# A change to a kernel

A Trainium2 kernel in Tile. Each change is traced through the code before it is run; then its result is given, and at the end why.

## The inputs

From the reference program:

~~~python
D_MODEL = 1024
BATCH = 1
SEQ = 1024
DEPTH = 1
GRID_W = 64
D_MIX = D_MODEL
D_CONV = D_MIX // 2
D_ATTN = D_MIX - D_CONV
HEAD_DIM = 64
N_HEADS = D_ATTN // HEAD_DIM
CONV_WIDTH = 31
NA_ROWS = 8
NA_COLS = 16
D_FF = -(-8 * D_MODEL // (3 * 256)) * 256
D_IN = 2 * D_CONV + 3 * D_ATTN
EPS = 1e-6
kernel_name = "hybrid_conformer_conv_neighbourhood_attn_block"
_drawn_inputs = setup_inputs
def setup_inputs(seed: int = 0) -> dict:
    key = jax.random.key(seed)
    ks = jax.random.split(key, 16)
    f32 = jnp.float32
    n = lambda k, shape, s: (jax.random.normal(k, shape, f32) * s).astype(f32)
    return {
        "x": n(ks[0], (BATCH, SEQ, D_MODEL), 1.0),
        "norm1_g": 1.0 + n(ks[1], (DEPTH, D_MODEL), 0.02),
        "w_in": n(ks[2], (DEPTH, D_MODEL, D_IN), D_MODEL ** -0.5),
        "q_norm_g": 1.0 + n(ks[3], (DEPTH, HEAD_DIM), 0.02),
        "k_norm_g": 1.0 + n(ks[4], (DEPTH, HEAD_DIM), 0.02),
        "rpb": n(ks[5], (DEPTH, N_HEADS, 2 * NA_ROWS - 1, 2 * NA_COLS - 1), 0.1),
        "dw_kernel": n(ks[6], (DEPTH, CONV_WIDTH, D_CONV), CONV_WIDTH ** -0.5),
        "dw_bias": n(ks[7], (DEPTH, D_CONV), 0.02),
        "conv_ln_g": 1.0 + n(ks[8], (DEPTH, D_CONV), 0.02),
        "conv_ln_b": n(ks[9], (DEPTH, D_CONV), 0.02),
        "w_out": n(ks[10], (DEPTH, D_MIX, D_MODEL), D_MIX ** -0.5),
        "norm2_g": 1.0 + n(ks[11], (DEPTH, D_MODEL), 0.02),
        "w_gate": n(ks[12], (DEPTH, D_MODEL, D_FF), D_MODEL ** -0.5),
        "w_up": n(ks[13], (DEPTH, D_MODEL, D_FF), D_MODEL ** -0.5),
        "w_down": n(ks[14], (DEPTH, D_FF, D_MODEL), D_FF ** -0.5),
    }
def setup_inputs(seed=0):
    import zlib
    import numpy as np
    out = dict(_drawn_inputs(seed))
    spreads = {}
    factors = {'norm1_g': 5.151,
     'q_norm_g': 8.0,
     'k_norm_g': 8.0,
     'rpb': 5.783,
     'dw_bias': 11.391,
     'conv_ln_g': 19.796,
     'conv_ln_b': 19.197,
     'norm2_g': 4.093}
    for name, (base, spread) in spreads.items():
        noise = np.random.default_rng([zlib.crc32(name.encode()), seed]).standard_normal(out[name].shape)
        drawn = base * np.exp(spread * noise) if base else spread * noise
        out[name] = __import__('jax').numpy.asarray(drawn.astype(out[name].dtype))
    for name, factor in factors.items():
        out[name] = (out[name] * factor).astype(out[name].dtype)
    return out
~~~

## The kernel

This version passes the check below. Parts that the changes do not touch are left out, as marked.

~~~python
import numpy as np
import concourse.bass as bass
import concourse.tile as tile
from concourse import bacc, bass_utils, mybir
F32 = mybir.dt.float32
F32R = mybir.dt.float32r
AF = mybir.ActivationFunctionType
OP = mybir.AluOpType
PSUM = bass.MemoryType.PSUM
P = 128
D = 1024
S = 1024
# ... lines 13 to 64 left out
def build(ctx, tc, a):
# ... lines 66 to 118 left out
    def want(src, name, dst, sub=(pool,)):
        chunks.append((src, name, dst, sub))
    def issue(queue=None):
        if pos[0] < len(chunks):
            src, name, _, _ = chunks[pos[0]]
# ... lines 124 to 131 left out
    def take(n=1, ahead=True):
        for _ in range(n):
# ... lines 134 to 136 left out
            _, _, dst, sub = chunks[i]
# ... lines 138 to 140 left out
            if ahead and pos[0] < i + 4:
# ... lines 142 to 158 left out
    def g_pair(name, into):
        def dst():
            hl = (G(name + "h", F32R), G(name + "l", F32R))
            into.append(hl)
            return hl
        return dst
    def quad(name, into):
        held, n = [], [0]
        def dst():
            if not held:
                held.append(H(name, F32R))
# ... lines 170 to 172 left out
            into.append(hl)
# ... lines 174 to 187 left out
    def wo_dst(d, k0):
        def dst():
            if (d, k0 // 4) == (1, 1):
                if not woq:
                    woq.append(H(f"wo{d}{k0}", F32R))
# ... lines 193 to 207 left out
    FIRST, SECOND, ALL = slice(0, 256), slice(256, 512), slice(0, 512)
# ... lines 209 to 211 left out
    def load_xt(h, kp, sl):
        if (h, kp) not in xr:
            xr[h, kp] = G(f"xt{h}{kp}").rearrange("p (k s) -> p k s", s=512)
        ks = slice(1, 2) if (h, kp, sl) == (0, 0, FIRST) else slice(0, 2)
        nc.sync.dma_start(xr[h, kp][:, ks, sl], a["xt"][h, kp][:, ks, sl])
# ... lines 217 to 241 left out
    for _ in range(9):
# ... lines 243 to 286 left out
    def r_rows(h):
        if not rb:
            rb.append(G("rb"))
# ... lines 290 to 306 left out
    def channel_sum(c):
        if c == 1:
            cs.append(G("cs"))
# ... lines 310 to 316 left out
    def conv_taps():
        for c in range(4):
# ... lines 319 to 329 left out
            for _ in range(2 * len(SIDE)):
# ... lines 331 to 336 left out
    def side_taps():
        for c in range(4):
# ... lines 339 to 342 left out
            aside.append([pa, False])
# ... lines 344 to 358 left out
    def pump(n):
        for _ in range(n):
# ... lines 361 to 397 left out
    TD, TQ = {"m6": 0, "m7": 1, "m5": 2, "m4": 3}, {"P5": 0, "P6": 1, "P7": 2, "P3": 3}
# ... lines 399 to 411 left out
        to, w = [rows_of_(sums_of[n][q], e) for q in (0, what)]
        return to[o:min(o + m, to.shape[0])], w[o:min(o + m, to.shape[0])]
    def first(count=1):
        for n, o in [firsts.pop(0) for _ in range(min(count, len(firsts)))]:
            nc.sync.dma_start(*piece(n, o, 1, 512, 128 if n < 4 else 160))
    def add(count=1):
        for n, o in [adds.pop(0) for _ in range(min(count, len(adds)))]:
# ... lines 419 to 424 left out
    def step(post=None, n_taps=4):
        todo = pend[:]
        pend.clear()
        if post is not None:
            pend.append(post)
# ... lines 430 to 435 left out
    def head_post(n, t, z, lag=7):
        def f(n_taps):
# ... lines 438 to 442 left out
            woven.append(lambda: head_T(n, t, zn))
        return f
    def glu_step(c, h, part, accs, extra=None):
# ... lines 446 to 460 left out
        def val(n_taps):
            if h == 0:
                u.append([G(f"u{c}"), False])
# ... lines 464 to 469 left out
    def bias_tables():
# ... lines 471 to 495 left out
        for ty in (0, 2, 1):
            aside_dma.extend(lambda ty=ty, j=j: run(ty, j) for j in range(16))
            for rh in range(2):
                aside_dma.append(lambda rh=rh, ty=ty: fill2(rh, ty))
# ... lines 500 to 502 left out
    def behind(n=6):
        for _ in range(n):
# ... lines 505 to 575 left out
    glu_step(0, 1, 1, accs, lambda _: r_rows(1))
# ... lines 577 to 648 left out
    def score_mm(i):
# ... lines 650 to 655 left out
        for hh in range(2):
# ... lines 657 to 659 left out
            out.append(s)
# ... lines 661 to 776 left out
    late_ps.append(ctx.enter_context(tc.tile_pool(name="psd", bufs=1, space=PSUM)))
# ... lines 778 to 798 left out
    def proj(m, h, ks, sel=None, every=1):
        out = cols(acc[m, h], sel)
        for n, k in enumerate(ks):
# ... lines 802 to 812 left out
    def conv_dev(h):
        sq = []
        for c in range(4):
            w = of(c, h)
            dve.scalar_tensor_tensor(w, cw["m", h], -1.0 / 512, w, OP.mult, OP.add)
            sq.append(ST(f"sd{h}{c}"))
# ... lines 819 to 857 left out
    def fill(m, *ks):
# ... lines 859 to 862 left out
        proj(m, 0, ks, OUTER)
# ... lines 864 to 996 left out
    ON_POOL = {("S3", 0), ("S3", 3), ("A22", 1), ("S4", 3), ("S1", 2), ("S1", 3), (3, 2), (3, 4),
               (4, 2), (4, 4), (5, 1), (0, "m4"), (0, "m5"), (1, "m6")}
    ON_DVE = {(3, "m3"), (3, "m7"), (2, "m5"), (4, "m3"), (4, "m5"), (4, "m7"), (5, "m5"), (5, "m6")}
    QUAD_DVE = {("m1", 6, "P1"), ("m2", 6, "P1"), ("m2", 8, "P1"), ("m1", 4, "P6"), ("m1", 8, "P6"), ("m2", 8, "P7")}
    TOK_POOL, TOK_DVE = {("m2", 1), ("m2", 3)}, {("m1", 2), ("m2", 2), ("m2", 4)}
# ... lines 1002 to 1012 left out
    ORDER = ("m1", "m6", "m7", "m2", "m5", "m4", "m3")
    ms = [m + h * QF for m in range(QF) for h in range(2)]
    products = [(i, p) for i0 in (0, 2) for p in ("m1", "m2") for i in (i0, i0 + 1)]
    products += [(i, p) for p in ("m7", "m4", "m6", "m5", "m3") for i in range(2)]
    PARTS = {"m1": {-7: ("P1", "P6"), -5: ("P2", "P5", "P7"), -3: ("P3", "P4")},
             "m2": {-1: ("P1", "P6"), 0: ("P2", "P5", "P7"), 2: ("P3", "P4")}}
    FIRST_I = {"m1": 4, "m2": 6}
    parted = lambda i, p: i >= FIRST_I.get(p, FB)
    products += [(i, p) for i in range(2, FB) for p in ORDER if not parted(i, p) and (i > 3 or p not in ("m1", "m2"))]
    starts = {i: products.index((i, "m6")) for i in range(2, FB, 2)}
    parts_at = {}
    for i, n0 in starts.items():
        for m, at_ in PARTS.items():
            for o, g in at_.items() if parted(i, m) else ():
                parts_at.setdefault(n0 + o, []).append((m, i, g))
    LEAD = {"load": 2, "P1": -2, "P6": -2, "P7": -2, "P4": -1}
    EARLY = [(i, p) for i0, ps_ in ((0, ("m1", "m2", "m7", "m4", "m6", "m5")), (2, ("m1", "m2")), (0, ("m3",))) for p in ps_
             for i in (i0, i0 + 1)]
    tasks = [(EARLY.index(ip) if ip in EARLY else n, ip) for n, ip in enumerate(products)]
    for n, gs in parts_at.items():
        for m, i, g in gs:
            tasks += [(n - LEAD[q] - 0.5, (m, i, q)) for q in (("load",) if "P1" in g else ()) + g if q in LEAD]
    tasks.sort(key=lambda w: w[0])
    quad, raw4, sum4 = {}, {}, {}
    def prep_part(m, i, p):
        j, o, sub = (m, i), 512 * (m == "m2"), dve if (m, i, p) in QUAD_DVE else pool
# ... lines 1039 to 1045 left out
        if p == "P1":
            quad[j, 0] = lr(G(f"qa{i}{m}", F32R))
            split(*quad[j, 0], w[:, :512], (sub,))
        elif p == "P6":
# ... lines 1050 to 1056 left out
        elif p == "P7":
# ... lines 1058 to 1065 left out
    def quarter_of(m, q):
        k, c = divmod(q, 2)
        k = 2 * k + HK * (m == "m2")
        return [w[:, k:k + 2, c * 256:c * 256 + 256] for w in h2]
    def tok_sum(m, n):
# ... lines 1071 to 1073 left out
        for k in range(2):
            x11, x12, x21, x22 = [xT[2 * q + k + HK * (m == "m2")][:, e:e + 256] for q in range(2) for e in (0, 256)]
# ... lines 1076 to 1086 left out
    TOK = {17: [(tok_split, "m1", 2)], 18: [(tok_split, "m1", 1)], 19: [(tok_split, "m1", 3)], 21: [(tok_split, "m1", 4)],
           31: [(tok_split, "m2", 3)], 33: [(tok_split, "m2", 1)], 34: [(tok_split, "m2", 2)], 37: [(tok_split, "m2", 4)]}
    def part(m, i, p):
        j = (m, i)
        if p == "P1":
            tmp4[j] = ST(f"qu{i}{m}"), {}
        t, banks = tmp4[j]
        w = {"P1": 0, "P2": 0, "P6": 1, "P5": 1, "P3": 1}.get(p, 2)
        if p in ("P1", "P6", "P7"):
            banks[w] = (tp if w == 2 else mm)(f"q{i}{w}{m}")
        acc = banks[w][:, :256]
        q, h = {"P1": (0, 0), "P2": (0, 1), "P5": (1, 0), "P6": (1, 1), "P7": (2, 0), "P3": (2, 1), "P4": (3, 0)}[p]
        l = [w[:, h * 256:h * 256 + 256] for w in quad[j, q]]
        n = {"P5": 1, "P6": 2, "P7": 3, "P4": 4}.get(p)
        r = tok4[m, n] if n else quarter_of(m, {"P1": 0, "P2": 2, "P3": 3}[p])
        for k in range(2):
            mac(acc, [w[:, k * P:(k + 1) * P] for w in l], [w[:, k] for w in r],
                k == 0 and p in ("P1", "P6", "P7"), k == 1)
        c1, u = t[:, :256], t[:, 256:]
        if p == "P2":
            if m == "m1":
# ... lines 1108 to 1110 left out
        to = gt if m == "m1" else sl
        o = {"P2": lambda: to[i][:, :256], "P3": lambda: to[i][:, 256:512], "P4": lambda: to[i + 1][:, :256],
             "P5": lambda: to[i + 1][:, 256:512], "P7": lambda: to[i + 1][:, 256:512], "P1": lambda: c1,
             "P6": lambda: u}[p]()
        r = gt[i + 1][:, 768:] if m == "m2" else o
        if p in ("P1", "P2"):
            act.copy(o, acc)
        else:
            dve.tensor_tensor(r if p == "P5" else o, acc, {"P4": u, "P7": r}.get(p, c1), OP.add)
        if m == "m2" and p in ("P3", "P4"):
            b = i + (p == "P4")
            dve.tensor_tensor(sl[b], sl[b], gt[b][:, :512], OP.add)
            act.activation(sl[b], sl[b], AF.Silu)
    def prep(n=1, upto=None):
        while tasks and (n > 0 if upto is None else tasks[0][0] <= upto):
# ... lines 1126 to 1131 left out
            if i > 3 and p == "m6":
                add()
            if i > 1 and p in ("m6", "m7"):
                t_sums(i, (1, 2) if p == "m6" else (3, 4))
            b = {"m1": (0, 0), "m2": (0, 1), "m3": (1, 1)}.get(p)
            m = {"m5": 0, "m6": 1, "m7": 2, "m4": 3}.get(p)
            src = lr(raw_gu[i, b[0]])[b[1]] if b else lr(tsum[i, m // 2])[m % 2]
            if i < 4 and p in ("m1", "m2"):
                top[i, p] = lr(tq_slot(("tqb", "tqc")[i // 2], i % 2 + 2 * (p == "m2"), F32R))
# ... lines 1141 to 1144 left out
            if p == ("m7" if i in (2, 3) or parted(i, "m2") else "m2"):
                load_gu(i + 2, 0)
            if p == "m3":
# ... lines 1148 to 1186 left out
    for kb, at_ in enumerate(((2, 0), (2, 3), (2, 6), (3, 1), (3, 4), (3, 7), (4, 3), (4, 7))):
        beside.setdefault(at_, []).append(lambda kb=kb: h2_one(kb))
    for m, h in units:
        part_ = CONV if (m, h) in acc else ATTN + CONV
        for n in range(KB):
            woven.append(lambda fs=beside.get((m if h else m - KB, n), ()): [f() for f in fs])
# ... lines 1193 to 1204 left out
            first(2)
        if h == 1 and m in (1, 2, 3, 4, 5, 6):
            prep(2)
    sop["A11"], sop["A12"] = ([[w[:, o + k] for k in range(HK)] for w in h2] for o in (0, HK))
    sd = dr.tile([QF, P, 7 * 512], F32, name="sd")
    LEFT = {"m1": "A11", "m2": "A12", "m3": "S4", "m4": "A22", "m5": "S1", "m6": "S2", "m7": "S3"}
    gt, bank, sl, u2, late = {}, {}, {}, {}, []
    def product(i, p):
        w = {"m1": "A", "m2": "A", "m7": "D", "m4": "D"}.get(p, "B")
        alone = p == "m2" and parted(i, "m1")
        first = p in ("m1", "m6", "m7") or alone
        if alone:
            if i % 2 == 0:
                pair_sl[0] = cx(f"A{i}"), cx(f"A{i + 1}")
            bank[i, w] = pair_sl[0][i % 2]
        elif first:
            bank[i, w] = (tp if w == "D" and i > 1 else mm)(f"{w}{i}")
        acc, (th, tl), s = bank[i, w], top.pop((i, p)), sop[LEFT[p]]
        for k in range(HK):
            mac(acc, [q[:, k * P:(k + 1) * P] for q in (th, tl)], [s[h][k] for h in range(2)],
                k == 0 and first, k == HK - 1)
            weave()
        return acc
    def gate2(i, acc):
        dve.tensor_tensor(acc, acc, u2[i], OP.add)
        act.activation(acc, acc, AF.Silu)
    def up2(i, r, acc):
        dve.tensor_tensor(r, acc, r, OP.mult)
        keep(i, 1, r)
    def evac(i, p, acc):
        if p == "m1":
            gt[i] = G(f"g{i}")
        l, r = lr(gt[i])
        if p == "m1":
            act.copy(l, acc)
        elif p == "m6":
            u2[i] = ST(f"u2{i}")
            dve.tensor_tensor(u2[i], acc, l, OP.add)
            if i < 2:
                gate2(i, bank[i, "D"])
        elif p == "m2":
            sl[i] = ST(f"sl{i}") if i < 4 else acc
            if parted(i, "m1"):
                dve.tensor_tensor(acc, acc, l, OP.add)
            act.activation(sl[i], acc, AF.Silu)
        elif p in ("m5", "m7"):
            dve.tensor_tensor(r, acc, l if p == "m7" else r, OP.add)
            if i < 2 and p == "m5":
                up2(i, r, bank[i, "D"])
        elif p == "m3":
            dve.tensor_tensor(l, acc, l, OP.add)
            late.append(lambda: (dve.tensor_tensor(l, sl[i], l, OP.mult), keep(i, 0, l)))
        elif i > 1:
            gate2(i, acc)
            late.append(lambda: up2(i, r, acc))
    kept = {}
    def keep(i, j, w):
        k, h = divmod(i, 2)
        kept[h, j] = w
        if (j, h) != (1, 0):
            c = {(0, 0): 4, (0, 1): 5, (1, 1): 6}[j, h]
            nc.sync.dma_start(sd[k][:, c * 512:(c + 1) * 512], w)
        seen.add((i, j))
        if all((2 * k + hh, jj) in seen for hh in range(2) for jj in range(2)):
            g11, g21, g12, g22 = kept[0, 0], kept[0, 1], kept[1, 0], kept[1, 1]
            q = [G(f"sd{k}{n}") for n in range(2)]
            (s1, s2), (s3, s4) = lr(q[0]), lr(q[1])
            def f(n):
                o, x, y = ((s1, g22, g21), (s2, s1, g11), (s3, g11, g21), (s4, g12, s2))[n]
                if n % 2:
                    dve.scalar_tensor_tensor(o, x, -1.0, y, OP.mult, OP.subtract)
                else:
                    dve.tensor_tensor(o, x, y, OP.subtract)
                if n in (1, 3):
                    nc.sync.dma_start(sd[k][:, n // 2 * 1024:n // 2 * 1024 + 1024], q[n // 2])
            extra.extend(lambda n=n: f(n) for n in range(4))
    seen, extra = set(), []
    LAST, NQ = QF - 1, 5
    COL = {"m1": 4, "m2": 5, "m6": 1, "m5": 0, "m7": 2, "m3": 3, "m4": 6}
    def mixed(m, others, text):
# ... lines 1285 to 1292 stand in the diff
        while n:
            if room < (2 if len(p) == 2 else 1):
                room, shelf = 4, entries[-1][0] + 1 if entries else 0
            m = min(n, room)
            entries.append((shelf, (p, k, 0) if len(p) == 2 else (p, k0, m)))
            k0, n, room = k0 + m, n - m, room - m
    single = [e for _, e in entries if not e[2]]
    sraw, wraw, blk, ops, om, left_on = {}, {}, {}, {}, {}, {}
    xq, sums = {}, {}
    def weights(p, k):
        return td[TD[p], k] if p in TD else {"m1": w11, "m2": w21, "m3": w22}[p][k]
    def load_entry(n):
        if n >= len(entries):
            return
        p, k, m = entry = entries[n][1]
        if m:
            src = tq if p[2:] in TQ else a["wq"]
            q = TQ[p[2:]] if p[2:] in TQ else {"P1": 0, "P2": 2, "P4": 3}[p[2:]]
            w = wraw[entry] = G(f"wf{n}")[:, :256 * m].rearrange("p (k s) -> p k s", s=256)
            nc.sync.dma_start(w, src[p[1] == "3", q, k:k + m].rearrange("k p s -> p k s"))
            return
        i = single.index(entry)
        if i % 2 == 0:
            sraw[i // 2], wraw[i // 2] = R(f"sr{n}"), G(f"wr{n}")
        nc.sync.dma_start(lr(sraw[i // 2])[i % 2], sd[k][:, COL[p] * 512:(COL[p] + 1) * 512])
        nc.sync.dma_start(lr(wraw[i // 2])[i % 2], weights(p, k))
    def quarters(m):
        xq[m] = H(f"x{m}").rearrange("p (q k s) -> p q k s", q=4, s=256), G(f"y{m}").rearrange("p (q s) -> p q s", q=4)
    def quarter_sums(m):
        sums[m] = [G(f"z{m}{n}").rearrange("p (k s) -> p k s", s=256) for n in (2, 3)] + [ST(f"z{m}")]
    def load_quarters(m, j, hs=(0, 1)):
        for h in hs:
            w = xq[m][0][:, 2 * h:2 * h + 2, j] if j < 4 else xq[m][1][:, 2 * h:2 * h + 2]
            nc.sync.dma_start(w, sd[j + 5 * h][:, COL[m] * 512:(COL[m] + 1) * 512].rearrange("p (c s) -> p c s", c=2))
    def parts_of(m, j4):
        x = [xq[m][1][:, q] if j4 else xq[m][0][:, q] for q in range(4)]
        return x + ([sums[m][2][:, o:o + 256] for o in (0, 256)] if j4 else sums[m][:2])
    def quarter_sum(m, n, j4):
        x11, x12, x21, x22, t2, t3 = parts_of(m, j4)
        o, l, q = ((t3, x22, x12), (x12, x12, x11), (t2, x22, x12), (t2, t2, x21))[n]
        dve.tensor_tensor(o, l, q, OP.subtract)
    def prep_entry(shelf, entry):
        p, k, n = entry
        if shelf not in blk:
            blk[shelf] = [H(f"op{shelf}", F32R), 0]
            left_on[shelf] = len([0 for w, _ in entries if w == shelf])
        w, o = blk[shelf]
        size = 1024 * (n or 2)
        blk[shelf][1] += size
        q = w[:, o:o + size].rearrange("p (w k s) -> p w k s", w=4, s=256 if n else 512)
        load_entry(n_prep[0] + 5)
        if n:
            m, part_ = p[:2], p[2:]
            i = {"P1": 0, "P2": 2, "P3": 3, "P4": 4, "P5": 1, "P6": 4, "P7": 5}[part_]
            for k0, k1 in ((k, min(k + n, 4)), (max(k, 4), k + n)):
                if k0 < k1:
                    x = parts_of(m, k0 == 4)[i]
                    x = x[:, k0:k1] if k0 < 4 else x[:, None]
                    split(q[:, 0, k0 - k:k1 - k], q[:, 1, k0 - k:k1 - k], x, (dve,))
            split(q[:, 2], q[:, 3], wraw.pop(entry), (dve,))
            if (part_, k + n) == ("P6", NQ):
                for j4 in range(2):
                    quarter_sum(m, 3, j4)
        else:
            q = q[:, :, 0]
            i = single.index(entry)
            for h, src in enumerate((sraw, wraw)):
                split(q[:, 2 * h], q[:, 2 * h + 1], lr(src[i // 2])[i % 2], (dve,))
        ops[entry] = q
# ... lines 1362 to 1371 stand in the diff
            if n_prep[0] == len(entries):
                return
            shelf, entry = entries[n_prep[0]]
            if shelf not in blk and sum(v > 0 for v in left_on.values()) == AHEAD:
                return
            prep_entry(shelf, entry)
            n_prep[0] += 1
    on_shelf = {e: s for s, e in entries}
    def used(entry):
        left_on[on_shelf[entry]] -= 1
    after = {1: lambda: (act.activation(warm, eps, AF.Silu), [norm2(k, 1) for k in range(HK)], lefts("S3", upto=2)),
             3: lambda: [left("S3", k, "split") for k in (2, 3)],
             4: lambda: lefts("A22", first=lambda k: norm2(k + HK, 1)),
             5: lambda: lefts("S2"),
             6: lambda: [left("S1", k, "sum cast") for k in range(HK)],
             7: lambda: left("S1", 0, "sub"),
             8: lambda: [left("S1", k, "sub") for k in (1, 2)],
             9: lambda: (left("S1", 3, "sub"), prep(), [tok_sum("m1", w) for w in (1, 2)]),
             10: lambda: (prep(), [left("S4", k, "sum cast") for k in range(HK)]),
             11: lambda: [left("S4", k, "sub") for k in (0, 1)],
             12: lambda: ([left("S4", k, "sub") for k in (2, 3)], prep(), tok_sum("m1", 3)),
             15: lambda: tok_sum("m1", 4),
             18: lambda: [tok_sum("m2", w) for w in (1, 3)],
             19: lambda: [tok_sum("m2", w) for w in (2, 4)]}
    prep(4)
    for n, (i, p) in enumerate(products):
        first()
        if n in (6, 10, 13):
            add()
        if n == 1:
            woven.extend([lambda: token_sums(1), lambda: None, lambda: None, lambda: token_rows(1)])
        pacc = product(i, p)
        evac(i, p, pacc)
        if n in after:
            after[n]()
        while late and p != "m4":
            late.pop(0)()
        due = extra and p in ("m2", "m5", "m7", "m6", "m3")[:5 if parted(i, "m2") else 4]
        if due and not parted(i, "m1"):
            extra.pop(0)()
        for m, i0, g in parts_at.get(n, ()):
            for q in g:
                part(m, i0, q)
        if n > 11:
            prep(upto=n + (4 if n > 14 else 6))
        if due and parted(i, "m1"):
            extra.pop(0)()
        for f, *w in TOK.get(n, ()):
            f(*w)
        if i == FB - 1 and p == "m7":
            for q in range(5):
                load_entry(q)
        if i == FB - 1 and p in ("m5", "m4", "m3"):
            prep_items(1 + (p == "m5"))
    while late:
        late.pop(0)()
    while extra:
        extra.pop(0)()
    GA = [mm(f"A{t}d") for t in range(4)]
    GB = [tp("B0d"), tp("B1d"), cx("B2d"), cx("B3d")]
    BANKS = {"m1": GA, "m2": GB, "m3": GA, "m6": GA, "m5": GA, "m7": GB, "m4": GB}
    PLACE = {"m2": (0, 0), "m3": (0, 1), "m4": (1, 0), "m7": (1, 1)}
    HOME = {"m2": ("m", 0), "m3": ("m", 2048), "m4": ("u", 0), "m7": ("u", 2048)}
    def home(p, t):
        w, o = HOME[p]
        return om[w][:, o + t * 512:o + t * 512 + 512]
    def load_res(p, t):
        tok, d = PLACE[p]
        nc.sync.dma_start(home(p, t), xd[4 * d + t][:, tok * 512:(tok + 1) * 512])
    def store(p, t, w, queue=None, o=0):
        tok, d = PLACE[p]
        o += tok * 512
        (queue or (nc.scalar if p == "m4" else nc.sync)).dma_start(a["out"][4 * d + t][:, o:o + w.shape[-1]], w)
    def finish(p, t):
        acc = BANKS[p][t]
        for to in {"m1": ("m2",), "m6": ("m4",), "m5": ("m7", "m3"), "m7": ("m7",), "m4": ("m4",)}[p]:
            w = home(to, t)
            dve.tensor_tensor(w, w, acc, OP.subtract if to in ("m7", "m3") else OP.add)
        if p == "m7" or p == "m4" and t < 3:
            store(p, t, home(p, t))
    def down(p, k, t):
        acc, q = BANKS[p][t], ops[p, k, 0]
        mac(acc, [q[:, 2 + h, t * P:(t + 1) * P] for h in range(2)], [q[:, h] for h in range(2)],
            k == 0 and p in ("m1", "m7"), k == LAST)
# ... lines 1456 to 1458 left out
        return w.rearrange("p (t s) -> p t s", t=2)
    def onto(m, r, c, w, minus=False, done=False):
        part_, o = HOME[m]
        v = quarter(om[part_][:, o:o + 2048], r, c)
        dve.tensor_tensor(v, v, plane(w), OP.subtract if minus != (m == "m3") else OP.add)
        if done:
            for t in range(2):
                store(m, 2 * r + t, v[:, t], None, c * 256)
    def fine(entry):
        p, k0, n = entry
        m, part_ = p[:2], p[2:]
        banks, q = BANKS[m], ops[entry]
        w = {"P1": 0, "P2": 0, "P6": 1, "P5": 1, "P3": 3}.get(part_, 2)
        for j in range(n):
            for t in range(2):
                mac(banks[w][:, t * 256:(t + 1) * 256], [q[:, 2 + h, j, t * P:(t + 1) * P] for h in range(2)],
                    [q[:, h, j] for h in range(2)], part_ in ("P1", "P6", "P7") and k0 + j == t == 0, False)
        used(entry)
        if k0 + n < NQ:
            return
        if part_ == "P1":
            om[m, 1] = ST(f"c1{m}")
            act.copy(om[m, 1], banks[0])
            onto(m, 0, 1, om[m, 1])
            onto(m, 1, 1, om[m, 1], True)
        elif part_ == "P6":
            om[m, 2] = ST(f"c2{m}")
            dve.tensor_tensor(om[m, 2], banks[1], om[m, 1], OP.subtract)
            onto(m, 1, 0, om[m, 2])
        elif part_ == "P7":
            onto(m, 1, 1, banks[2], True)
        elif part_ == "P5":
            onto(m, 0, 1, banks[1], True)
        elif part_ == "P2":
            onto(m, 0, 0, banks[0], done=True)
            rest(m, 1, 1, 0)
            onto(m, 1, 0, banks[1])
            used((m, LAST, 0))
        elif part_ == "P3":
            onto(m, 0, 1, banks[3], done=True)
        else:
            onto(m, 1, 0, banks[2], True, True)
    def rest(m, w, r, c):
        q = ops[m, LAST, 0]
        for t in range(2):
            o = r * 256 + t * P
            mac(BANKS[m][w][:, t * 256:(t + 1) * 256], [q[:, 2 + h, o:o + P] for h in range(2)],
                [q[:, h, c * 256:c * 256 + 256] for h in range(2)], t == 0 and (r, c) in ((0, 1), (1, 0)), False)
    def pair_end(p, tail=False):
        for ts in ((0,), (1,), (2,)) if tail else ((0,), (1,), (2, 3)):
            for t in ts:
                for k in (LAST - 1, LAST):
                    down(p, k, t)
            for t in ts:
                finish(p, t)
            if 2 in ts:
                for k in (LAST - 1, LAST):
                    used((p, k, 0))
            if 1 in ts or 3 in ts:
                prep_items(1)
            if tail and 1 in ts:
                finish(p, 3)
    for _, entry in entries:
        p, k, n = entry
        if n:
            fine(entry)
        elif p in ("m2", "m3"):
            rest(p, 0, 0, 0)
            rest(p, 3, 0, 1)
            rest(p, 1, 1, 1)
            onto(p, 1, 1, BANKS[p][1], done=True)
        elif k == LAST:
            pair_end(p, p == "m4")
        elif k < LAST - 1 and (p, k) not in (("m5", 0), ("m6", 0)):
            ahead = (p, k) in (("m5", 1), ("m6", 1))
            for k_, t in [(k_, t) for ts in ((0, 1), (2, 3)) for k_ in (0, 1) for t in ts] if ahead else [(k, t) for t in range(4)]:
                down(p, k_, t)
            for k_ in (0, 1) if ahead else (k,):
                used((p, k_, 0))
            if (p, k) == ("m1", 4):
# ... lines 1539 to 1550 stand in the diff
                    om["u"] = H("ou")
                for k_ in (0, 1) if ahead else (k,):
                    if k_ < 8:
                        load_res(("m4", "m7")[k_ // 4], k_ % 4)
            if p == "m5" and 0 < k < 5:
                load_res("m3", k - 1)
        prep_items(2)
    for half in range(2):
        acc, part_ = GA[half][:, :256], slice(half * 256, half * 256 + 256)
        for k in (LAST - 1, LAST):
            q = ops["m4", k, 0]
            mac(acc, [q[:, 2 + h, 3 * P:] for h in range(2)], [q[:, h, part_] for h in range(2)], k == LAST - 1, k == LAST)
        w = home("m4", 3)[:, part_]
        dve.tensor_tensor(w, acc, w, OP.add)
        store("m4", 3, w, (nc.scalar, nc.sync)[half], half * 256)
def kernel(**inputs):
    arrays = layout(inputs)
    nc = bacc.Bacc("TRN2", target_bir_lowering=False, num_devices=1, dynamic_dma_scratch_size=256)
    aps, ins = {}, {}
    for k, v in arrays.items():
        ins[f"in_{k}"] = v
        aps[k] = nc.dram_tensor(f"in_{k}", v.shape, mybir.dt.from_np(v.dtype), kind="ExternalInput").ap()
    aps["out"] = nc.dram_tensor("out_0_dram", (KB, P, S), F32, kind="ExternalOutput").ap()
    with tile.TileContext(nc) as tc:
        body(tc, aps)
    r = bass_utils.run_bass_kernel_spmd(nc, [ins], core_ids=[0])
    out = r.results[0]["out_0_dram"].reshape(D, 2, 4, 16, 8)
    return np.ascontiguousarray(out.transpose(1, 4, 2, 3, 0)).reshape(1, S, D)
~~~

## The check

Each version is built for the chip and then run in the instruction-level simulator with its race detector on. The run must end, and the outputs must be finite and agree with the reference within bounds. A version can fail by a data race, a semaphore race, a deadlock, NaN or inf, wrong values, a read of memory that it has not written, or a refusal by the build. The simulator fills memory that was never written with NaN and refuses most reads of bytes that still belong to an earlier tile. Tile gives a tile its slot at its first write; tiles of one tag take their slots in the order in which the code first writes them, while other ready work may be reordered; a deadlock over slots is found when the kernel is built.

## Change 1, to the kernel above

~~~diff
--- before.py
+++ after.py
@@ -1285,8 +1285,8 @@
         left = [(p, k) for p in others for k in range(QF)]
         return [left.pop(0) if w == "." else (m, LAST) if w == "L" else (m + w, NQ) for w in text.split()]
     stream = [("m1", k) for k in range(QF)]
-    stream += mixed("m2", ("m6", "m5"), ". . . . . P1 . . . . P6 . .  . . P7 . . P5 . L . P2 . . P3 . P4 . .")
-    stream += mixed("m3", ("m7", "m4"), ". . . . . P1 . . . . P6 . . P7 . . P5 . L . P2 . . P3 . P4 . . . .")
+    stream += mixed("m2", ("m6", "m5"), ". . . . . P1 . . . . P6 . .  . . P7 . P5 . L . P2 . P3 . P4 . . . .")
+    stream += mixed("m3", ("m7", "m4"), ". . . . . . . P1 . . P6 . . P7 . . P5 L . P2 . P3 . . P4 . . . . .")
     entries, room = [], 0
     for p, k in stream:
         k0, n = 0, 2 if len(p) == 2 else k
@@ -1362,10 +1362,11 @@
         for f, *w in beside_prep.get((p, k), ()) if not n else ():
             f(*w)
     beside_prep = {(p, 4): [(quarter_sums, m)] for m, p in (("m2", "m6"), ("m3", "m7"))}
-    for m, p in (("m2", "m6"), ("m3", "m7")):
+    for m, p, ks in (("m2", "m6", (5, 6, 7, 8)), ("m3", "m7", (7, 7, 8, 8))):
         for n in range(3):
-            beside_prep.setdefault((p, 5 + n), []).append((quarter_sum, m, n, False))
-            beside_prep.setdefault((p, 8), []).append((quarter_sum, m, n, True))
+            beside_prep.setdefault((p, ks[n]), []).append((quarter_sum, m, n, False))
+        for n in range(3):
+            beside_prep.setdefault((p, ks[3]), []).append((quarter_sum, m, n, True))
     n_prep, AHEAD = [0], 4
     def prep_items(n):
         for _ in range(n):
@@ -1539,12 +1540,12 @@
                 om["m"] = H("om")
             if p == "m1" and 4 < k < 9:
                 load_res("m2", k - 5)
-            if p in ("m1", "m5"):
+            if (p, k) in (("m1", 0), ("m5", 4)):
                 m = {"m1": "m2", "m5": "m3"}[p]
-                if m not in xq:
-                    quarters(m)
-                    due = [(m, j, (h,)) for h in range(2) for j in range(5)]
-                for _ in range(3 if ahead else 2 if k == 0 else 1):
+                quarters(m)
+                due = [(m, j, (h,)) for h in range(2) for j in range(5)]
+            for _ in range(2 if (p, k) in (("m1", 0), ("m5", 4), ("m5", 6), ("m5", 8)) else 1):
+                if due:
                     load_quarters(*due.pop(0))
             if p == "m6":
                 if k == 1:
~~~

### Trace

1. The diff, hunk by hunk.
 - `mixed` texts: reorders down-projection entries. Touches `entries`, shelves `op{shelf}`, banks GA/GB, homes in `om`, and `wf`/`wr`/`sr` tiles.
 - `beside_prep`: m2 sums stay at m6 5, 6, 7, 8. For m3, sums n=0 and 1 move to m7 7, and n=2 plus the three j4 sums sit at m7 8.
 - Quarter loads: m3's `xq` tiles are created at (m5,4) instead of (m5,1). Ten loads are drained from `due` on every ordinary single entry.

2. Do the texts still consume exactly 22 entries? QF is 11 (D_FF 2816), so `left` holds 22. The m2 dots are 5+4+4+1+1+1+1+1+4 = 22. The m3 dots are 7+2+2+2+0+1+1+2+5 = 22. Neither `left.pop(0)` on an empty list nor a dropped entry arises.

3. Does the order within m2 and m3 still make the recurrence right? Both texts keep P1 P6 P7 P5 L P2 P3 P4.
 - Bank 0 starts with P1, is copied to `c1`, then takes `rest(p, 0, 0, 0)` and P2.
 - Bank 1 starts with P6, takes P5 and `rest(p, 1, 1, 1)`, is read by `onto`, then restarts in P2's `rest(m, 1, 1, 0)`, where (1,0) gives the start flag.
 - Bank 2 starts with P7 and accumulates P4. Bank 3 starts in L through (0,1) and takes P3.
 - Each `done=True` is the last update of its quarter: (1,1) at L, (0,0) at P2, (0,1) at P3, (1,0) at P4. The Trainium skill's PSUM page says a start clears the whole bank's bits, and every start here has t == 0, before the other half. The values are kept.

4. Do neighbouring products share those banks? During m2's parts the singles are m6 and m5, on GA, while m2 is on GB. P4 of m2 now precedes m5's last four entries, so m7 starts GB later still. m3 uses GA only after m5's `pair_end`, which subtracts GA into home m3. The final half blocks on GA follow P4 of m3. No overlap is created, and Tile orders the reads and restarts.

5. Packing, four units a shelf. m1 fills s0 to s4, with m1_10 and m6_0 on s5; then s6 m6_1,2; s7 m6_3,4; s8 P1(0,4); s9 P1(4,1), m6_5; s10 m6_6,7; s11 m6_8, P6(0,2); s12 P6(2,3); s13 m6_9,10; s14 m5_0,1; s15 P7(0,4); s16 P7(4,1), m5_2, P5(0,1); s17 P5(1,4); s18 m5_3, L; s19 m5_4, P2(0,2); s20 P2(2,3); s21 m5_5, P3(0,2); s22 P3(2,3); s23 m5_6, P4(0,2); s24 P4(2,3); s25 m5_7,8; s26 m5_9,10.
 m3: s27 m7_0,1; s28 m7_2,3; s29 m7_4,5; s30 m7_6, P1(0,2); s31 P1(2,3); s32 m7_7,8; s33 P6(0,4); s34 P6(4,1), m7_9; s35 m7_10, P7(0,2); s36 P7(2,3); s37 m4_0,1; s38 P5(0,4); s39 P5(4,1), L; s40 m4_2, P2(0,2); s41 P2(2,3); s42 m4_3, P3(0,2); s43 P3(2,3); s44 m4_4,5; s45 P4(0,4); s46 P4(4,1), m4_6; s47 m4_7,8; s48 m4_9,10.

6. Can AHEAD = 4 block an entry that is about to be consumed? L is released only in P2. For m2, s18 stays open while s19 and s20 are used: three open shelves. For m3, it is s39, s40, s41: also three. The pair m7_9, m7_10 holds s34 and s35. m6_0 holds s5 while s6 is used. There is always a fourth place, and `prep_items(2)` outpaces one consumption per trip. `ops[entry]` is present.

7. Are split parts legal? P5 (1,4) gives ranges (1,4) and (4,5), the latter through `x[:, None]`; (2,3) gives (2,4) and (4,5); P5 (0,1) gives (0,1) only. The weight slice `k:k + m` stays within five. P6 of m2 ends with (2,3) and P6 of m3 with (4,1), both with k+n == NQ, so `quarter_sum(m, 3, j4)` is issued once per j4.

8. Is each quarter loaded before it is read? m2: (m1,0) issues two and k = 1..8 one each, ten in all, as before. m3: (m5,4) issues 2, then 1, 2, 1, 2 through (m5,8), making eight; (m5,9) and (m5,10) issue none; (m7,0) and (m7,1) issue the last two, h=1 with j=3 and j=4. The loop has no test on p, so those two are reached.
 - P1 of m3 reads x11, whose h=0 loads end at (m5,6). Its first part is on s30, which opens only after s26 is released in `pair_end("m5")`. Written.
 - The first sum reads x22 at the preparation of (m7,7) on s32. With s29, s30, s31 open, s32 needs s28 closed, hence (m7,3) consumed. The last load, at (m7,1), is issued two trips earlier in code. The late load was the sharpest suspicion, and this shelf limit closes it.

9. Are the in-place sums ordered? At m7_7: t3 = x22 - x12, then x12 = x12 - x11. At m7_8: t2 = x22 - x12, then the j4 trio in the same order. `quarter_sums` ran at (m7,4). P6 follows m7_8 in `entries`, so t2 exists; P7 and P5 follow it, and P4 reads t2 after sum 3. P1 reads only x11, which no sum writes. P2 and P3 read x21 and x22, unwritten by sums.

10. `due` exists from (m1,0) on, is empty by (m1,8), and is guarded by `if due:`. `quarters("m3")` runs once, since (m5,4) is visited once in that branch.

11. Slots. The definitions of H, G, ST and R are left out, so totals cannot be formed; live sets in code order can be compared. For H, four shelves, xm2, xm3 and the two `om` tiles are the bound in both versions, with a shorter xm2/xm3 overlap now. For G, six prefetched entries at worst hold four `wf` and two `wr` (P3a, P3b, m5_6, P4a, P4b, m5_7), plus ym2, one z tile and at most ym3, nine. The former text had P3a, P3b, m5_8, P4a, P4b, m5_9 with the same three others, also nine. For ST, zm3 is still first written before c1m3, because s32 is prepared before s31 is used up. No added slot wait is visible, though the unseen helpers leave a remainder of risk.

12. DMA sources: `sd` and the quarter tables are complete before this loop, and the m3 loads only move later. The residual loads for m2, m4, m7 and m3 keep their conditions, and each precedes its first `finish` or `onto`.

13. Weighing: counts, banks, sums and stores all close. The riskiest new access is the `quarter_sum` read of the m3 quarters whose loads now run into (m7,1); it is closed by `if shelf not in blk and sum(v > 0 for v in left_on.values()) == AHEAD`. Slot deadlock is the residual possibility. The version is expected to pass.

Verdict before the run: it passes the check (chance of passing: 88 in 100).

### Result

The version passed the check. It also gave the right result on a Trainium2 chip.

## Why change 1 passed

A near version read memory that it had not written, or went out of bounds:

~~~text
RuntimeError: Attempt to read data for sbuf tensor ym3_8915 (id: 926) accessed memory that's potentially conflicting with
  - sd101_8105 (line 77, 
~~~

From that version to this one:

~~~diff
--- before.py
+++ after.py
@@ -1545,5 +1545,5 @@
                 quarters(m)
                 due = [(m, j, (h,)) for h in range(2) for j in range(5)]
-            for _ in range(1 + ((p, k) == ("m1", 0))):
+            for _ in range(2 if (p, k) in (("m1", 0), ("m5", 4), ("m5", 6), ("m5", 8)) else 1):
                 if due:
                     load_quarters(*due.pop(0))
~~~

The tight place is the j4 half of the m3 quarters. `xq[m][1]` (`ym3`) gets its h=0 half from the fifth load and its h=1 half (x21, x22) from the tenth. The first three j4 sums run in the preparation of (m7,8), and n=0 already reads x22.

Shelf 32 holds m7_7 and m7_8. With `AHEAD` = 4 it opens when shelf 28 closes, so both entries are prepared by `prep_items(2)` at the end of the (m7,3) trip. The loads sit in the branch `k < LAST - 1`, so (m5,9) and (m5,10) issue none. The passing line gives 2+1+2+1+2 = 8 loads on (m5,4) to (m5,8), and (m7,0) and (m7,1) issue the last two, two trips before the read.

The near version issues one load per trip: five on m5, then (m7,0) to (m7,4). Its tenth load comes one trip after the read in code order. At the read, the x11 to x22 data for j<4 have all had their loads issued, which fits the message naming `ym3` and no `xm3`. `ym3` already had its slot from the h=0 load, and half of it still belonged to `sd101`, one of the `G(f"sd{k}{n}")` tiles. The message prints no instruction, but the code leaves one reader: the parts of P1 take only x11 from `ym3`, so the j4 sum with n=0 is the first to read x22. The deciding rule, that most reads of bytes that still belong to an earlier tile are refused, is the check's, and the message names the two tiles in conflict.

The trace in hindsight. The forecast was right. Step 8 decided it: ten m3 loads ending at (m7,1), against shelf 32 opening once (m7,3) is consumed. Recounted, both hold; the sharper read is the j4 trio at m7_8, prepared in the same `prep_items(2)` as m7_7. Step 5's packing, step 2's 22 dots each and step 7's ranges also recount. Step 11 rested on the left-out definitions of H, G, ST and R; its count of at most nine G tiles in both texts recounts, but cannot give a total. Step 12's source ordering also leans on left-out lines. The pass settles the slot-deadlock doubt of steps 11 and 13 in the build, and the chip run gave the right result.

To carry over. When loads are metered one or two per trip and their reader runs in a look-ahead preparation, count the trip that issues the last load, skipping trips outside the branch, and compare it with the trip at which the shelf limit first lets the reader be prepared.
